# A change to a kernel

A Trainium2 kernel in Tile. Each change is traced through the code before it is run; then its result is given, and at the end why.

## The inputs

From the reference program:

~~~python
D_MODEL = 1024
BATCH = 1
SEQ = 128
DEPTH = 1
DEC_BATCH = 1
DEC_SEQ = 512
PAST_LEN = 128
GRID_W = 64
HEAD_DIM = 64
H_A = 8
H_B = 8
KV_B = 2
G_B = H_B // KV_B
W_A = H_A * HEAD_DIM
W_B = H_B * HEAD_DIM
KV_W_B = KV_B * HEAD_DIM
MIX_WIDTH = W_A + W_B
IN_WIDTH = 3 * W_A + W_B + 2 * KV_W_B
NA_ROWS = 8
NA_COLS = 16
SWA_WINDOW = 128
BLOCK = 128
D_FF = 2816
ROPE_THETA = 10000.0
EPS = 1e-6
NEG_INF = -1e30
kernel_name = 'hybrid_natten_swa_diffusion_step'
_first_inputs = setup_inputs
_narrow_inputs = setup_inputs
~~~

The reference program's inputs, by name, type and shape:

~~~text
x_prompt: float32 [1, 128, 1024]
x_sample: float32 [1, 512, 1024]
cache_a_k: float32 [1, 1, 128, 8, 64]
cache_a_v: float32 [1, 1, 128, 8, 64]
cache_b_k: float32 [1, 1, 128, 2, 64]
cache_b_v: float32 [1, 1, 128, 2, 64]
c: float32 [1, 1024]
c_ctx: float32 [1024]
w_mod: float32 [1, 1024, 6144]
b_mod: float32 [1, 6144]
g_mix_pre: float32 [1, 1024]
g_mix_post: float32 [1, 1024]
g_ffn_pre: float32 [1, 1024]
g_ffn_post: float32 [1, 1024]
w_in: float32 [1, 1024, 2304]
rpb_a: float32 [1, 8, 15, 31]
sink_b: float32 [1, 2, 4]
g_grp_a: float32 [1, 512]
g_grp_b: float32 [1, 512]
w_out: float32 [1, 1024, 1024]
w_up: float32 [1, 1024, 5632]
conv_w: float32 [1, 3, 5632]
conv_b: float32 [1, 5632]
w_down: float32 [1, 2816, 1024]
~~~

## The kernel

This version passes the check below. Parts that the changes do not touch are left out, as marked.

~~~python
from contextlib import ExitStack
import concourse.bass as bass
import concourse.tile as tile
from concourse import mybir
from concourse._compat import with_exitstack
from concourse.masks import make_identity
F32 = mybir.dt.float32
F32R = mybir.dt.float32r
ACTF = mybir.ActivationFunctionType
ALU = mybir.AluOpType
AX = mybir.AxisListType
D = 1024
KD = 8
# ... lines 14 to 16 left out
NF = 22
# ... lines 18 to 29 left out
):
# ... lines 31 to 50 left out
    ws_ = ctx.enter_context(tc.tile_pool(name="ws", bufs=1))
    wr_ = ctx.enter_context(tc.tile_pool(name="wr", bufs=2))
    pp_ = ctx.enter_context(tc.tile_pool(name="p", bufs=8))
    fp_ = ctx.enter_context(tc.tile_pool(name="fp", bufs=2))
    qp_ = ctx.enter_context(tc.tile_pool(name="q", bufs=2))
    pt_ = ctx.enter_context(tc.tile_pool(name="pt", bufs=6))
    sm_ = ctx.enter_context(tc.tile_pool(name="sm", bufs=24))
    dr_ = ctx.enter_context(tc.tile_pool(name="dr", bufs=1, space=bass.MemoryType.DRAM))
    psx = ctx.enter_context(ExitStack())
    psg = psx.enter_context(tc.tile_pool(name="psg", bufs=2, space=bass.MemoryType.PSUM))
    pss = psx.enter_context(tc.tile_pool(name="pss", bufs=2, space=bass.MemoryType.PSUM))
    pst = psx.enter_context(tc.tile_pool(name="pst", bufs=2, space=bass.MemoryType.PSUM))
    pso = psx.enter_context(tc.tile_pool(name="pso", bufs=2, space=bass.MemoryType.PSUM))
    def const(shape, name, dt=F32):
        return cp_.tile(shape, dt, tag=name, name=name)
# ... lines 66 to 75 stand in the diff
        return fp_.tile(shape, dt, tag="fp", name=name)
    def QT(shape, name, dt=F32):
        return qp_.tile(shape, dt, tag="q", name=name)
    def PT(shape, name, dt=F32):
        return pt_.tile(shape, dt, tag="pt", name=name)
    def SM(shape, name):
        return sm_.tile(shape, F32, tag="sm", name=name)
    PSB = {"g": psg, "s": pss, "t": pst, "o": pso}
    def PS(kind, name):
        return PSB[kind].tile([128, 512], F32, tag=kind, name=name)
    def f(ap):
        return ap.bitcast(F32)
    def act(out, in_, func=ACTF.Copy, **kw):
        return nc.scalar.activation(out=out, in_=in_, func=func, **kw)
    def tt(out, a, b, op, eng=None):
        return (eng or nc.vector).tensor_tensor(out=out, in0=a, in1=b, op=op)
    def ts(out, a, s1, s2, op0, op1=None, eng=None):
        e = eng or nc.vector
        if op1 is None:
# ... lines 95 to 98 left out
    def split(hi, lo, src):
        act(hi, src)
        tt(lo, src, f(hi), ALU.subtract)
    def mm(out, l, r, start, stop, **kw):
        return nc.tensor.matmul(out, l, r, start=start, stop=stop, skip_group_check=True, **kw)
    def mm3(out, lh, ll, rh, rl, start, stop):
        mm(out, lh, rh, start, False)
        mm(out, lh, rl, False, False)
        mm(out, ll, rh, False, stop)
# ... lines 108 to 111 left out
    cpad = const([128, KD, 32], "cpad")
    G1 = const([128, KD, 2], "G1")
    S1 = const([128, KD, 2], "S1")
    G2 = const([128, KD, 2], "G2")
    S2 = const([128, KD, 2], "S2")
# ... lines 117 to 126 left out
    def rstd(ss, n, name):
        v = SM([128, 1], name + "v")
        ts(v, ss, 1.0 / n, EPS, ALU.mult, ALU.add, eng=nc.gpsimd)
        r = SM([128, 1], name + "r")
        tt(r, v, nhalf, ALU.pow, eng=nc.gpsimd)
# ... lines 132 to 142 left out
    rp = FP([8, 15, 31], "rp")
    rows1 = FP([128, 128], "rows1")
    xp_ = [PT([128, 2, D], f"xs{t}") for t in range(3)]
# ... lines 146 to 162 left out
    def load_rows(n):
        for _ in range(n):
            src, dst = rows.pop(0)
# ... lines 166 to 173 left out
    rpx_ = PT([8, 2, 15, PW], "rpx")
# ... lines 175 to 179 left out
    scr = dr_.tile([2, 16, 120, PW], F32, name="scr")
    ftab = dr_.tile([2, 16, 120 * 32], F32, name="ftab")
# ... lines 182 to 187 left out
    def load_wm(k):
        t = wm[k] = U([128, 2, KD, 128], f"wm{k}")
        for i in range(2):
            o = i * D + k * 128
            nc.sync.dma_start(out=t[:, i], in_=wmod[:, o:o + 128].rearrange("(k p) f -> p k f", p=128))
    def load_vw(st):
        w = WS([128, 2, 512], "vw")
# ... lines 195 to 205 left out
    def load_ftab():
        for v in range(2):
            sv = scr[v, 0]
            nc.sync.dma_start(
                out=ftab[v].rearrange("q (a k) -> q a k", k=32),
                in_=bass.AP(tensor=sv.tensor, offset=sv.offset + 15, ap=[[120 * PW - 1, 16], [PW, 120], [1, 32]]),
            )
    traw = {}
    def load_traw(h):
        traw[h] = t = PB([128, 2, 256], f"traw{h}")
# ... lines 216 to 239 left out
    hH = [U([128, 4, T], "hH0", F32R), None]
    hL = [U([128, 4, T], "hL0", F32R), None]
    xnT = [U([128, 4, T], f"xnT{i}") for i in range(2)]
    def x_norm(t):
        junk = wr_.tile([128, D], F32R, tag="wh", name="junk")
        ss = SM([128, 1], "ssx")
        act(junk, xt[t], ACTF.Square, accum_out=ss)
        r = rstd(ss, D, "rx")
        ts(xt[t], xt[t], r, None, ALU.mult)
    def x_trans(t, kbs=(0, 1)):
        for kb in kbs:
            ps = PS("st"[kb], "pxs")
            for i in range(4):
                k = kb * 4 + i
                nc.tensor.transpose(ps[:, i * 128:i * 128 + 128], xt[t][:, k * 128:k * 128 + 128], ident)
            dst = xnT[kb][:, :, t * 128:t * 128 + 128]
            src = ps.rearrange("p (k t) -> p k t", k=4)
            if kb:
# ... lines 258 to 261 left out
    for t in range(1, 5):
# ... lines 263 to 265 left out
        if t == 2:
            ps = PS("o", "psr1")
            nc.tensor.transpose(ps[:, 0:16], rows1[0:16, :], ident[0:16, 0:16])
            nc.vector.tensor_copy(T1[:, 0:16], ps[:, 0:16])
            for t_, o in ((0, W_CC), (1, W_C)):
                act(cpad[:, :, t_], T1[:, o:o + 8], ACTF.Silu)
        x_trans(t - 1)
    def rows_mod():
        ps = PS("o", "psr1")
        nc.tensor.transpose(ps[:, 0:72], rows1[0:72, :], ident[0:72, 0:72])
        nc.vector.tensor_copy(T1[:, 16:72], ps[:, 16:72])
    def rows_late():
        ps = PS("o", "psr1")
        nc.tensor.transpose(ps[:, 0:32], rows1[96:128, :], ident[96:128, 96:128])
        nc.vector.tensor_copy(T1[:, 72:104], ps[:, 0:32])
        for o, n in ((W_GF, 8), (W_GMP, 16)):
            ts(T1[:, o:o + n], T1[:, o:o + n], D ** 0.5, None, ALU.mult, eng=nc.gpsimd)
        ts(nsink, sink, -1.0, None, ALU.mult, eng=nc.gpsimd)
    class Stream:
        def __init__(self, srcs):
            self.srcs, self.w, self.s, self.nl, self.ns, self.nt = srcs, {}, {}, 0, 0, 0
        def load(self):
            if self.nl < len(self.srcs):
                w = self.w[self.nl] = WS([128, KD, 128], "wst", 1 if self.nl == 0 else 0)
                for o, n, f0 in self.srcs[self.nl]:
                    nc.sync.dma_start(
                        out=w[:, :, o:o + n], in_=win[:, f0:f0 + n].rearrange("(k p) f -> p k f", p=128))
                self.nl += 1
        def split(self):
            if self.ns < len(self.srcs):
                wh = wr_.tile([128, KD, 128], F32R, tag="wh", name="wh")
                wl = wr_.tile([128, KD, 128], F32R, tag="wl", name="wl")
                w = self.w.pop(self.ns)
                act(wh, w)
                if self.ns:
                    tt(wl, w, f(wh), ALU.subtract, eng=nc.vector if self.ns < 3 else nc.gpsimd)
                else:
                    for s_, e in ((slice(0, 4), nc.vector), (slice(4, 8), nc.gpsimd)):
                        tt(wl[:, s_], w[:, s_], f(wh[:, s_]), ALU.subtract, eng=e)
                self.s[self.ns] = (wh, wl)
                self.ns += 1
                if self.ns > 1:
                    self.load()
        def take(self):
            self.nt += 1
            return self.s.pop(self.nt - 1)
# ... lines 312 to 315 left out
    def ada_mm(ps_, chunks, c0, n):
        for k in range(KD):
            g = k % 4
            nc.tensor.matmul(
                ps_[32 * g:32 * g + 32, c0:c0 + n], cpad[:, k, :], chunks(k),
                start=(k < 4), stop=(k >= 4), tile_position=(0, 32 * g), skip_group_check=True,
            )
    hx = PT([128, 2, KD, 128], "hx", F32R)
    hxH, hxL = hx[:, 0], hx[:, 1]
    def hh(k, lo, s):
        return (hL if lo else hH)[k // 4][:, k % 4, s]
    pv_ = [None] * 5
    vwt = {}
    VS = [slice(512, 640), None, slice(64, 192), slice(192, 320), slice(320, 448)]
    VO = (0, 2, 3, 4, 1)
    mps = {}
    def ada_a(k, i):
        if i == 0:
            mps[k] = PS("o", "psada")
        ada_mm(mps[k], lambda j: wm[k][:, i, j, :], 128 * i, 128)
        if i == 1:
            m = PB([128, 512], "m_sb")
            act(m[:, 0:256], mps[k][:, 0:256])
            mps[k] = m
    def ada_c(k):
        ps_ = PS("s", "pscol")
        m = mps[k]
        for i in range(2):
            nc.tensor.matmul(ps_[:, 2 * i:2 * i + 2], m[:, i * 128:i * 128 + 128], sel[:, 0:2], start=True, stop=True)
        bb = lambda i: T1[:, W_MODT + 8 * i + k:W_MODT + 8 * i + k + 1].to_broadcast([128, 2])
        tt(S1[:, k, :], ps_[:, 0:2], bb(0), ALU.add)
        tmp = SM([128, 2], "gtmp")
        tt(tmp, ps_[:, 2:4], bb(1), ALU.add)
        ts(G1[:, k, :], tmp, 1.0, T1[:, W_GM + k:W_GM + k + 1], ALU.add, ALU.mult)
    def vw_split(st):
        wh = wr_.tile([128, 2, 512], F32R, tag="wh", name="vwh")
        wl = wr_.tile([128, 2, 512], F32R, tag="wl", name="vwl")
        for j in (slice(0, 1), slice(1, 2)) if st == 0 else (slice(0, 2),):
            act(wh[:, j], vw[st][:, j])
            tt(wl[:, j], vw[st][:, j], f(wh[:, j]), ALU.subtract, eng=nc.gpsimd)
        vwt[st] = (wh, wl)
    def hidden(k):
        kb, kk = k // 4, k % 4
        if k == 4:
            hH[1] = U([128, 4, T], "hH1", F32R)
            hL[1] = U([128, 4, T], "hL1", F32R)
        hf = QT([128, T], "hf")
        for c_, t_ in ((slice(512, 640), 0), (slice(0, 512), 1)):
            g_, s_ = G1[:, k, t_:t_ + 1], S1[:, k, t_:t_ + 1]
            act(hH[kb][:, kk, c_], xnT[kb][:, kk, c_], ACTF.Identity, scale=g_, bias=s_)
            ts(hf[:, c_], xnT[kb][:, kk, c_], g_, s_, ALU.mult, ALU.add)
        tt(hL[kb][:, kk, :], hf, f(hH[kb][:, kk, :]), ALU.subtract)
        for hx, hs in ((hxH, hH[kb]), (hxL, hL[kb])):
            nc.gpsimd.tensor_copy(hx[:, k, 0:64], f(hs[:, kk, 448:512]))
            nc.gpsimd.tensor_copy(hx[:, k, 64:128], f(hs[:, kk, 0:64]))
    def va_mm(t, k):
        wh, wl = vwt[k // 2]
        l_ = (hxH[:, k, :], hxL[:, k, :]) if t == 1 else (hh(k, 0, VS[t]), hh(k, 1, VS[t]))
        mm3(pv_[t], l_[0], l_[1], wh[:, k % 2, :], wl[:, k % 2, :], k == 0, k == KD - 1)
    CC = {}
    def load_cc(p):
        cc = CC[p] = FP([128, 3, 128], "cc")
# ... lines 378 to 391 left out
    for t, kd in zip(VO, "ggost"):
        pv_[t] = PS(kd, "psv")
    for k in range(KD - 1):
        for j, t in enumerate(VO):
            va_mm(t, k)
            if j == 1:
                ada_c(k + 1)
                hidden(k + 1)
                if k == 6:
                    stream.split()
# ... lines 402 to 423 left out
    def tab_ops(h, perm_engs):
        if h % 2 == 0:
            tp = PT([128, 2, 896], f"tab{h}")
# ... lines 427 to 429 left out
        def perm(n, o, v, j0, nj, p0, p1):
            def run():
                b_ = traw[h][p0:p1, v, :]
                src = bass.AP(tensor=b_.tensor, offset=b_.offset + 7 * 32 + j0 * 8,
                              ap=[list(b_.ap[0]), [8, nj], [-32, 8], [1, 8]])
                dst = tb[p0:p1, o:o + nj * 64].rearrange("p (j r c) -> p j r c", r=8, c=8)
                e = perm_engs[n % len(perm_engs)]
                act(dst, src) if e is nc.scalar else e.tensor_copy(dst, src)
# ... lines 438 to 447 left out
    def wtile(src, f0):
        w = WS([128, KD, 128], "wst")
        nc.sync.dma_start(out=w, in_=src[:, f0:f0 + 128].rearrange("(k p) f -> p k f", p=128))
        wh = wr_.tile([128, KD, 128], F32R, tag="wh", name="wh")
        wl = wr_.tile([128, KD, 128], F32R, tag="wl", name="wl")
        split(wh, wl, w)
        return wh, wl
    def splits(*parts):
        for h_, l_, s_ in parts:
            act(h_, s_)
        for h_, l_, s_ in parts:
            tt(l_, s_, f(h_), ALU.subtract)
# ... lines 460 to 464 left out
    def tgemm(w, ch):
        wh, wl = w
        ps_ = PS("g", "psg")
        s_ = slice(ch * 320, ch * 320 + 320)
        sd = side_gen(ps_[:, 320:450], m128)
        yield next(sd, 0.0)
        for k in range(KD):
            mm3(ps_[:, 0:320], wh[:, k, :], wl[:, k, :], hh(k, 0, s_), hh(k, 1, s_), k == 0, k == KD - 1)
            if k == 1:
                flush()
            if ch and k == 3 and stream.nt > 1:
                stream.split()
            yield 0.41 + (next(sd, 0.0) if k in (2, 7) else 0.0)
        pend.append(lambda: next(sd, 0.0))
        return ps_
    RW = [slice(0, 64), slice(64, 128)]
# ... lines 481 to 485 left out
    def k_ctx(kt, src, step, cnt):
# ... lines 487 to 489 left out
        split(dst(0), dst(1), src.unsqueeze(1).to_broadcast([128, cnt, 128]))
    def prompt_k_out(kp, dst):
        pt = PS("t", "pst")
        nc.tensor.transpose(pt[:, 0:128], kp, ident)
        ko = FP([128, 128], "ko")
# ... lines 495 to 497 left out
    def qk_gen(p):
        q = QT([128, 2, T], f"q{p}", F32R)
        if p:
            load_cc(p)
        cc = CC.pop(p)
        w = stream.take()
        ps0 = yield from tgemm(w, 0)
        pend.append(lambda: split(q[:, 0, 0:320], q[:, 1, 0:320], ps0[:, 0:320]))
        ps1 = yield from tgemm(w, 1)
        pend.append(lambda: split(q[:, 0, 320:640], q[:, 1, 320:640], ps1[:, 0:320]))
# ... lines 508 to 515 left out
        pt = PS("t", "pst")
# ... lines 517 to 527 left out
    def soft1(ps_, W, tab, hd=None):
# ... lines 529 to 559 left out
    def o_put(o, N, dH, dL, view, t0, n, ss, then=None):
# ... lines 561 to 574 left out
        ps_ = PS("o", "psst")
# ... lines 576 to 641 left out
    def prompt_job(qkt, ko, V, dst, n, ss, sk, then=None):
        t_ = []
        def job():
            q, kt = qkt()
            hv = [PS("s", "psS") for _ in range(2)]
            scores(hv, q, slice(512, 640), kt, ko, 128)
# ... lines 648 to 653 left out
            if sk is not None:
                tt(nm, nm, nsink[:, sk:sk + 5:4], ALU.min)
            pb = PB([128, 512], "P")
# ... lines 657 to 660 left out
            if sk is not None:
                es = SM([128, 2], "es2")
                tt(es, nm, sink[:, sk:sk + 5:4], ALU.add)
                act(es, es, ACTF.Exp)
            yield
            if sk is not None:
                tt(sm, sm, es, ALU.add)
# ... lines 668 to 672 left out
            pst_ = PS("t", "psT")
# ... lines 674 to 676 left out
            t = PB([128, 2, 256], "pt", F32R)
            t_.append(t)
            act(t[:, 0, :], pst_[:, 0:256])
            yield
            tt(t[:, 1, :], pst_[:, 0:256], f(t[:, 0, :]), ALU.subtract)
            yield
        def fin():
            t = t_[0]
            ob = PS("o", "psO")
            for e in range(2):
                cs_ = slice(e * 128, e * 128 + 128)
                pv_mm(ob, [(cs_, V(e), t[:, 0, cs_], t[:, 1, cs_])])
            yield 0.0
            o = PB([128, 512], "o32")
# ... lines 691 to 695 left out
    def stat(ss, dst):
        v = SM([128, 5], "stv")
        ts(v, ss, 1.0 / 512, EPS, ALU.mult, ALU.add, eng=nc.gpsimd)
        tt(dst, v, nhalf.to_broadcast([128, 5]), ALU.pow, eng=nc.gpsimd)
    m128 = T2[:, 0:128]
    sides = []
    def side_load(i=1):
        if sides and sides[0][1] is None:
            cb = sides[0][0]
            w = sides[0][1] = WS([128, KD, 128], "wms", i)
            nc.sync.dma_start(
                out=w, in_=wmod[:, cb * 128:cb * 128 + 128].rearrange("(k p) f -> p k f", p=128))
    def side_gen(ps_, m_, ahead=True):
        if not sides:
            return
        cb, w = sides.pop(0)
        what, k = cb // 8, cb % 8
        ada_mm(ps_, lambda k_: w[:, k_, :], 0, 128)
        yield 0.5
        act(m_, ps_[:, 0:128])
# ... lines 716 to 718 left out
        nc.tensor.matmul(ps_[:, 128:130], m_, sel[:, 0:2], start=True, stop=True, skip_group_check=True)
        yield 0.11
        bb = T1[:, W_MODT + cb:W_MODT + cb + 1].to_broadcast([128, 2])
        if what == 3:
            tt(S2[:, k, :], ps_[:, 128:130], bb, ALU.add)
        else:
            tmp = SM([128, 2], "gtmp")
            tt(tmp, ps_[:, 128:130], bb, ALU.add)
            if what == 4:
                ts(G2[:, k, :], tmp, 1.0, T1[:, W_GF + k:W_GF + k + 1], ALU.add, ALU.mult)
            else:
                gc = (W_GMP if what == 2 else W_GFP) + k
                ts((G1 if what == 2 else S1)[:, k, :], tmp, T1[:, gc:gc + 1], None, ALU.mult)
# ... lines 732 to 734 left out
    def fill_run(us, last=None):
        carry[0] += us
        while fill and carry[0] > 0:
            try:
                d = next(fill[0][1])
                if d is None:
                    break
                carry[0] -= d
            except StopIteration:
                name = fill.pop(0)[0]
                if last is not None and name == last:
# ... lines 746 to 748 left out
    class Pipe:
        p2 = p1 = cur = (None, None)
        fins = []
        def step(self):
            for x in list(self.fins):
                d = next(x[0], None)
                if d is None:
# ... lines 756 to 758 left out
        def slot(self, pre, nxt, fin, us):
            j2, f2 = self.p2
            j1 = self.p1[0]
# ... lines 762 to 782 left out
            for fn in bg[:4]:
                bg.pop(0)()
            fill_run(us / 2)
            self.p2, self.p1, self.cur = self.p1, self.cur, (nxt, fin)
# ... lines 787 to 790 left out
    def put_vb(t, src):
        d = (vb1 if t < 3 else vb2)[:, t % 3, :, :].rearrange("p h (s d) -> p h s d", s=2)
        split(d[:, :, 0, :], d[:, :, 1, :], src.rearrange("p (h d) -> p h d", h=2))
    def rope(src, o, n, dH, dL):
        mask = [i ^ 16 for i in range(32)]
        rx = FP([128, 2, 320], "rx")
# ... lines 797 to 800 left out
        tt(x_, x_, sh, ALU.add)
        js = slice(o // 64, (o + n) // 64)
        split(jview(dH)[:, js], jview(dL)[:, js], x_.rearrange("p (j r c) -> p j r c", r=8, c=8))
    def kb_gen():
        nonlocal kvU, kbt, vb1, vb2, cs
        cs_t = PT([128, 1664], "cs")
# ... lines 807 to 809 left out
        kvU = U([128, 2576], "kvU", F32R)
        kbt = kvU[:, 0:1792].rearrange("p (e c) -> p e c", e=2)
        vb1 = kvU[:, 1792:2560].rearrange("p (t h d) -> p t h d", t=3, h=2)
        kx = FP([128, 640], "kx")
# ... lines 814 to 821 left out
        p1 = yield from tgemm(w, 1)
        vb2 = U([128, 3, 2, 128], "vb2", F32R)
        pt = PS("t", "pstb")
        nc.tensor.transpose(pt[:, 0:128], ccb[:, 0], ident)
        def last():
            rope(p1[:, 0:192], 320, 192, dH, dL)
            split(kbt[:, 0, 768:896], kbt[:, 1, 768:896], p1[:, 192:320])
            nc.vector.tensor_copy(kbp, p1[:, 192:320])
# ... lines 830 to 833 left out
    def vb_gen():
        w = stream.take()
        vbT = FP([128, T], "vbT")
        vv = jview(vbT[:, 0:512])
        p0 = yield from tgemm(w, 0)
        pend.append(lambda: act(vv[:, 0:5], p0[:, 0:320].rearrange("p (j r c) -> p j r c", j=5, r=8)))
        p1 = yield from tgemm(w, 1)
        def a():
            act(vv[:, 5:8], p1[:, 0:192].rearrange("p (j r c) -> p j r c", j=3, r=8))
            act(vbT[:, 512:640], p1[:, 192:320])
            pend.append(b)
        def b():
            pt = PS("t", "pstb")
# ... lines 847 to 849 left out
        def c_(pt):
            for t in range(4):
                put_vb(1 + t, pt[:, t * 128:t * 128 + 128])
            pt2 = PS("t", "pstb")
            nc.tensor.transpose(pt2[:, 0:128], vbT[:, 512:640], ident)
            pend.append(lambda: d_(pt2))
        def d_(pt2):
            put_vb(0, pt2[:, 0:128])
            vbo = FP([128, 128], "vbo")
# ... lines 859 to 862 left out
    def qb_gen(g):
        q = QB[g] = QT([128, 2, T], f"qb{g}", F32R)
# ... lines 865 to 868 left out
        p1 = yield from tgemm(w, 1)
        def last():
            rope(p1[:, 0:192], 320, 192, dH, dL)
            split(q[:, 0, 512:640], q[:, 1, 512:640], p1[:, 192:320])
# ... lines 873 to 876 left out
    def window_jobs(g):
        pts = [None, None]
        def tile_job(t):
            q = QB[g]
            ks, W = KB[t]
            ps2 = [PS("s", "psS") for _ in range(2)]
            scores(ps2, q, slice(128 * t, 128 * t + 128), kbt, ks, W)
# ... lines 884 to 889 left out
            pst2 = [PS("t", "psT") for _ in range(2)]
            for kv in range(2):
                for n, c0 in enumerate(TW[t]):
                    if c0 is not None:
# ... lines 894 to 896 left out
            if t == 0:
                for kv in range(2):
                    al = U if g == 3 and kv else PT
# ... lines 900 to 906 left out
            for kv in range(2):
                for a, b in rs:
                    lH, lL = (x[:, 4 * t + a:4 * t + b, :] for x in pts[kv])
                    tt(lL, pc[kv][:, a:b, :], f(lH), ALU.subtract)
            yield
        def fin():
            o = PB([128, 512], "o32")
            for kv in range(2):
                ob = PS("o", "psO")
                B = lambda a, b, n: tuple(x[:, a:b:n, :] for x in pts[kv])
                pv_mm(ob, [
                    (slice(0, 512), vbt(5, kv), *B(0, 16, 4)),
                    (slice(0, 256), vbt(1, kv), *B(2, 6, 3)),
                    (slice(0, 384), vbt(2, kv), *B(3, 10, 3)),
                    (slice(128, 512), vbt(3, kv), *B(7, 14, 3)),
                    (slice(256, 512), vbt(4, kv), *B(11, 15, 3)),
# ... lines 923 to 929 left out
    def load_wo(grp, half, i, pool=None, ws=None):
        if pool is None:
            t = U([128, 2, 2, 512], "wo", F32R)
            H, L = t[:, 0], t[:, 1]
        else:
            H, L = (pool.tile([128, 2, 512], F32R, tag=g_, name="wo" + g_) for g_ in ("wh", "wl"))
        fs = slice(half * 512, half * 512 + 512)
        raw = []
        def load():
            w = WS([128, 2, 512], "wo", ws)
            raw.append(w)
# ... lines 941 to 949 left out
        def put(j, lo):
            kk = 2 * i + j
            gcol = T1[:, (W_GB if grp else W_GA) + kk:(W_GB if grp else W_GA) + kk + 1]
            if lo:
                stt(L[:, j], raw[0][:, j], gcol, f(H[:, j]), ALU.mult, ALU.subtract)
            else:
                act(H[:, j], raw[0][:, j], scale=gcol)
        return (H, L), [load] + [lambda j=j, lo=lo: put(j, lo) for j in range(2) for lo in range(2)]
# ... lines 958 to 960 left out
    Y = {}
    drained = []
    wa = {}
    def wa_gen(half):
        yield 0.0
        for t in range(5):
            if half == 0 and t % 2 == 0:
                while t == 4 and not drained:
                    yield None
                y2 = PT([128, 2, D], f"Y{t}")
                Y[t], Y[t + 1] = y2[:, 0], y2[:, 1]
            ps_ = PS("g", "psya")
            sl = slice(t * 128, t * 128 + 128)
            for k in range(4):
                mm3(ps_, oa[0][:, k, sl], oa[1][:, k, sl], *(x[:, k % 2] for x in wa[half, k // 2]), k == 0, k == 3)
# ... lines 976 to 978 left out
            pend.append(lambda t=t, ps_=ps_: act(Y[t][:, half * 512:half * 512 + 512], ps_, scale=rA[:, t:t + 1]))
    Vt = [U([128, 5, 4, 2, 64], f"V{i}", F32R) for i in range(2)]
    def v_put(t):
# ... lines 982 to 984 left out
        if t == 0:
            vo = FP([128, 512], "vo")
# ... lines 987 to 992 left out
    stream.split()
# ... lines 994 to 1008 left out
    oa = [U([128, 4, T], f"oa{i}", F32R) for i in range(2)]
    ob_ = []
    def pre_natten(p):
        def run():
# ... lines 1013 to 1019 left out
            else:
                fill.append(("kb", kb_gen()))
# ... lines 1022 to 1024 left out
    def pre_window(g):
        def run():
            fill_run(1e9)
            for _ in range(4 if g == 0 else 1):
                flush()
            if g == 0:
                ob_.extend(U([128, 4, T], f"ob{i}", F32R) for i in range(2))
            if g == 2:
                wa[0, 0], ops = load_wo(0, 0, 0, wr_, 0)
                bg.extend(ops)
            if g == 3:
                wa[0, 1], ops = load_wo(0, 0, 1, wr_, 0)
# ... lines 1037 to 1045 left out
    slots = []
# ... lines 1047 to 1062 left out
                pre = lambda: stat(ssA, rA)
            slots.append((pre, job, fin, us))
            pre = None
        slots.append((None, *prompt_job(
            lambda g=g: (QB[g], kbt), 768, lambda kv: vbt(0, kv),
            lambda g=g: [o[:, g, 0:128] for o in ob_], g, ssB, g), us))
    for sl in slots:
        pipe.slot(*sl)
    for n in range(9):
        if n == 3:
            drained.append(1)
        pipe.slot(None, None, None, 2.0)
    fill.append(("wa1", wa_gen(1)))
# ... lines 1076 to 1086 stand in the diff
                        cols[:, half * 4 + i, t_:t_ + 1].to_broadcast([128, 128]), ident)
                o_ = gt[:, t_, half * 512:half * 512 + 512]
                if half:
                    act(o_, ps_)
                else:
                    nc.vector.tensor_copy(o_, ps_)
        return gt[:, 0], gt[:, 1]
    gg1 = load_gate(G1, "gga")
    wb = {}
    for half in range(2):
        for i in range(2):
            wb[half, i], ops = load_wo(1, half, i)
            run_ops(ops)
    h2H = [U([128, 4, 644], f"h2H{i}", F32R) for i in range(2)]
    h2L = [U([128, 4, 644], f"h2L{i}", F32R) for i in range(2)]
    PADS = (128, 641, 642, 643)
    for h_ in h2H + h2L:
        for o in PADS:
            nc.vector.memset(f(h_[:, :, o:o + 1]), 0.0)
    TO = [0, 129, 257, 385, 513]
# ... lines 1107 to 1112 stand in the diff
        srcs = (conv_w[0, 0], conv_w[0, 1]) if i == 0 else (conv_w[0, 2], conv_b[0])
        for j in range(2):
            nc.sync.dma_start(out=rows[j * 44:j * 44 + 44, :], in_=srcs[j].rearrange("(a b) -> a b", b=128))
        ps = PS("s", "psr2")
        nc.tensor.transpose(ps[:, 0:88], rows[0:88, :], ident[0:88, 0:88])
        nc.vector.tensor_copy(T2[:, i * 88:i * 88 + 88], ps[:, 0:88])
    xrp = [PT([128, 2, D], "xr") for _ in range(2)] + [None]
    xr = {}
    def load_x(t):
        if xrp[t // 2] is None:
            xrp[t // 2] = PT([128, 2, D], "xr")
        xr[t] = xrp[t // 2][:, t % 2, :]
        nc.sync.dma_start(out=xr[t], in_=(xp if t == 0 else xs[(t - 1) * 128:t * 128, :]))
    def rsq(a, b, name):
        v = SM([128, 1], name + "v")
        ts(v, a, b, D * EPS, ALU.add, ALU.add, eng=nc.gpsimd)
        r = SM([128, 1], name + "r")
        tt(r, v, nhalf, ALU.pow, eng=nc.gpsimd)
        return r
    ss2, xns = {}, {}
    HV = [slice(0, 512), slice(512, 1024)]
    pj = {}
    def p_mm(t, half):
        sl = slice(t * 128, t * 128 + 128)
        ps_ = pj[t, half] = PS("gso"[(2 * t + half) % 3], "psyb")
        for k in range(4):
            mm3(ps_, ob_[0][:, k, sl], ob_[1][:, k, sl], *(x[:, k % 2] for x in wb[half, k // 2]), k == 0, k == 3)
    def p_y(t, half):
        if half == 0:
            ss2[t] = SM([128, 2], "ssy")
        yh = Y[t][:, HV[half]]
        stt(yh, pj.pop((t, half)), rB[:, t:t + 1], yh, ALU.mult, ALU.add)
    def p_sq(t, half):
        jk = PB([128, 512], "jk")
        act(jk, Y[t][:, HV[half]], ACTF.Square, accum_out=ss2[t][:, half:half + 1])
    def p_z(t, half):
        yh = Y[t][:, HV[half]]
        tt(yh, yh, gg1[0 if t == 0 else 1][:, HV[half]], ALU.mult, eng=(nc.vector if half else nc.gpsimd))
    def p_r(t):
        ry[t] = rsq(ss2[t][:, 0:1], ss2[t][:, 1:2], "ry")
    def p_x(t):
        stt(Y[t], Y[t], ry[t], xr[t], ALU.mult, ALU.add)
    def p_sx(t):
# ... lines 1156 to 1161 stand in the diff
    ry = {}
    FG = []
    def p_T(t):
        for kb in range(2):
            pt = PS("t", "psh2")
            if t > 2:
                hf = FG[kb][:, :, TO[t]:TO[t] + 128]
            else:
                hf = PB([128, 512], "h2f").rearrange("p (k t) -> p k t", k=4)
            hfs[t, kb] = pt, hf
            for kk in range(4):
                k = kb * 4 + kk
                nc.tensor.transpose(pt[:, kk * 128:kk * 128 + 128], xns[t][:, k * 128:k * 128 + 128], ident)
    def p_h(t, kb, kks, dve=False):
        pt, hf = hfs[t, kb]
        ty = 0 if t == 0 else 1
        for kk in kks:
            k = kb * 4 + kk
            ks = slice(kk * 128, kk * 128 + 128)
            if dve:
                ts(hf[:, kk], pt[:, ks], G2[:, k, ty:ty + 1], S2[:, k, ty:ty + 1], ALU.mult, ALU.add)
            else:
                act(hf[:, kk], pt[:, ks], ACTF.Identity, scale=G2[:, k, ty:ty + 1], bias=S2[:, k, ty:ty + 1])
    def p_s(t, kb, lo):
        hv = hfs[t, kb][1]
        h_, l_ = (x[kb][:, :, TO[t]:TO[t] + 128] for x in (h2H, h2L))
        if lo:
            tt(l_, hv, f(h_), ALU.subtract)
        else:
            act(h_, hv)
    def p_e(t):
        h0, h1 = (hfs[t, kb][1] for kb in range(2))
# ... lines 1194 to 1206 stand in the diff
        p_h(t, 1, (0, 1))
        p_s(t, 1, 0)
    wu, wraw = {}, {}
    def up_w(fi, gv, early=False, part=0):
        f0 = (gv * NF + fi) * 128
        if early and part == 0:
            wraw[fi, gv] = WS([128, KD, 128], "wst")
            nc.sync.dma_start(out=wraw[fi, gv], in_=wup[:, f0:f0 + 128].rearrange("(k p) f -> p k f", p=128))
        elif early:
            if part == 1:
                u = PT([128, 2, KD, 128], "wu", F32R)
                wu[fi, gv] = u[:, 0], u[:, 1]
            h_, l_ = wu[fi, gv]
            if part == 1:
                act(h_, wraw[fi, gv])
            else:
                tt(l_, wraw[fi, gv], f(h_), ALU.subtract)
        else:
            wu[fi, gv] = wtile(wup, f0)
    up = {}
    raw = {}
    def up_mm(fi, gv, ch, bank=None):
        wh, wl = wu[fi, gv]
        cs_ = (C1, C2)[ch]
        if bank is None:
            bank = PS("g" if (fi, gv, ch) == (1, 1, 0) else "gsot"[(2 * fi + gv) % 4], "psu")[:, 0:HC]
        up[fi, gv, ch] = bank
        for k in range(KD):
            mm3(bank, wh[:, k, :], wl[:, k, :], h2H[k // 4][:, k % 4, cs_], h2L[k // 4][:, k % 4, cs_],
                k == 0, k == KD - 1)
    def up_ev(fi, gv, ch):
        if (fi, gv) not in raw:
            if fi == 0:
                raw[fi, gv] = FP([128, 644], "raw")
            else:
                if gv == 0:
                    raw["q"] = QT([128, 2, 644], "raw1")
                raw[fi, gv] = raw["q"][:, gv]
        act(raw[fi, gv][:, (C1, C2)[ch]], up.pop((fi, gv, ch)))
    cvs = {}
    def conv_a(fi, gv, src):
        fo = gv * NF + fi
        if fi not in cvs:
            cvs[fi] = QT([128, 2, 642], "cv")
        act(cvs[fi][:, gv], src[:, 0:642], ACTF.Identity, scale=T2[:, 44 + fo:45 + fo], bias=T2[:, 132 + fo:133 + fo])
    def conv_d(fi, gv, src):
        fo = gv * NF + fi
        o_ = cvs[fi][:, gv]
        stt(o_[:, 1:642], src[:, 0:641], T2[:, fo:fo + 1], o_[:, 1:642], ALU.mult, ALU.add)
        stt(o_[:, 0:641], src[:, 1:642], T2[:, 88 + fo:89 + fo], o_[:, 0:641], ALU.mult, ALU.add)
    def silu(fi):
        act(cvs[fi][:, 0], cvs[fi][:, 0], ACTF.Silu)
    def gate_mul(fi):
        cv = cvs.pop(fi)
        tt(cv[:, 0], cv[:, 0], cv[:, 1], ALU.mult)
        nc.sync.dma_start(out=aD[fi], in_=cv[:, 0])
    for t in range(4):
        load_x(t)
    for gv in range(2):
# ... lines 1266 to 1270 left out
    def side_next():
        for x in sides:
            if x[1] is None:
                x[1] = WS([128, KD, 128], "wms")
# ... lines 1275 to 1278 left out
    def tick():
        tn[0] += 1
        for g_ in list(act_sides):
            if next(g_, None) is None:
                act_sides.remove(g_)
        if sides and len(act_sides) < 2 and tn[0] > 7:
            g_ = side_gen(PS("gso"[len(sides) % 3], "psada"), PB([128, 128], "m2"), False)
            act_sides.append(g_)
            next(g_)
# ... lines 1288 to 1290 left out
    def p_hs(t):
        p_h(t, 0, range(4))
        p_h(t, 1, (2, 3), True)
        p_s(t, 0, 0)
        p_s(t, 0, 1)
    p_mm(0, 0)
    p_y(0, 0)
    p_sq(0, 0)
    p_z(0, 0)
    for t in range(5):
        p_mm(t, 1)
        if t == 4:
# ... lines 1303 to 1310 stand in the diff
            if t > 2:
                tick()
        p_y(t, 1)
# ... lines 1314 to 1319 stand in the diff
            p_hl1(t - 2)
        p_x(t)
        if t == 4:
            break
        tick()
        if t > 2:
            tick()
        if 1 < t < 4:
            p_s(t - 2, 1, 1)
            p_e(t - 2)
        p_mm(t + 1, 0)
        p_y(t + 1, 0)
# ... lines 1332 to 1347 left out
            load_x(4)
    up_w(1, 0, True, 1)
    up_w(1, 0, True, 2)
    p_sx(4)
    tick()
    up_mm(0, 1, 0)
    tick()
    p_T(3)
    p_n(4)
    up_w(1, 1, True, 1)
    p_hs(3)
    tick()
# ... lines 1360 to 1369 stand in the diff
    p_hl1(4)
    p_s(4, 1, 1)
    up_ev(0, 1, 0)
    up_mm(1, 1, 0)
    p_e(4)
    up_ev(1, 0, 0)
    up_ev(1, 1, 0)
    psx.close()
# ... lines 1378 to 1432 stand in the diff
    J = [(0, 191), (191, HC)]
# ... lines 1434 to 1443 stand in the diff
    B11, B21, B22 = (h2H[0], h2L[0], C1), (h2H[1], h2L[1], C1), (h2H[1], h2L[1], C2)
    T1_, T2_, T3_, T4_ = (*TF, C2), (*TF, C1), (*TG, C2), (*TG, C1)
# ... lines 1446 to 1556 stand in the diff
            act(jk, pd[t], ACTF.Square, accum_out=ssd[half][t])
            if half == 0:
                if t % 4 == 0:
                    y0t.append(PT([128, 4, 512], f"y0{t // 4}"))
                tt(y0t[t // 4][:, t % 4], pd[t], g_, ALU.mult)
                return
            r = rsq(ssd[0][t], ssd[1][t], "rd")
            yb = PB([128, 512], "yb")
            tt(yb, pd[t], g_, ALU.mult)
            dst = yp if t == 0 else ys[(t - 1) * 128:t * 128, :]
            for h_, y_ in enumerate((y0t[t // 4][:, t % 4], yb)):
                stt(Y[t][:, HV[h_]], y_, r, Y[t][:, HV[h_]], ALU.mult, ALU.add)
                nc.sync.dma_start(out=dst[:, HV[h_]], in_=Y[t][:, HV[h_]])
        wk = []
        for kk in range(11):
            w = WS([128, 2, 512], "wd")
            nc.sync.dma_start(
                out=w, in_=wdn[kk * 256:kk * 256 + 256, fs].rearrange("(k p) f -> p k f", p=128))
            wh = wr_.tile([128, 2, 512], F32R, tag="wh", name="wdh")
# ... lines 1576 to 1590 stand in the diff
                for j in range(2):
                    down(t, wk[kk], 2 * kk + j, j)
            fin(t)
def _consts():
    import numpy as np
    pos = np.zeros((2, 512), np.float32)
    n = 0
    for j in range(8):
        for r in range(8):
            for cc in range(8):
                pos[0, n] = r
                pos[1, n] = j * 8 + cc
# ... lines 1603 to 1628 left out
def kernel(**inputs):
# ... lines 1630 to 1637 left out
    for name in _INS + _CONST:
        a = _np.ascontiguousarray(consts[name] if name in consts else inputs[name])
        arrays[f"in_{name}_dram"] = a
        args.append(nc.dram_tensor(f"in_{name}_dram", a.shape, _mybir.dt.from_np(a.dtype), kind="ExternalInput").ap())
    for i, (shape, dtype) in enumerate(_OUTS):
        dt = _mybir.dt.from_np(_np.dtype(dtype))
        args.append(nc.dram_tensor(f"out_{i}_dram", shape, dt, kind="ExternalOutput").ap())
# ... lines 1645 to 1648 left out
~~~

## The check

Each version is built for the chip and then run in the instruction-level simulator with its race detector on. The run must end, and the outputs must be finite and agree with the reference within bounds. A version can fail by a data race, a semaphore race, a deadlock, NaN or inf, wrong values, a read of memory that it has not written, or a refusal by the build. The simulator fills memory that was never written with NaN and refuses most reads of bytes that still belong to an earlier tile. Tile gives a tile its slot at its first write; tiles of one tag take their slots in the order in which the code first writes them, while other ready work may be reordered; a deadlock over slots is found when the kernel is built. The race detector takes semaphore waits and drains, with what follows from them, as order. Queue order serves between TensorE's matmuls and transposes, except in the row-tile case below; on another engine it does not order a compute instruction's write after an earlier compute instruction's read, whatever the distance. It also counts as data races, when nothing orders them, two engines on one PSUM bank and 32-partition quadrant, reads included; two matmuls from different row tiles of one tiling mode into one bank and quadrant; and two Pool instructions in which different Q7 cores both read or both write the same 16 partitions, the cores being counted from each operand's start partition. A wait on an engine's compute instruction covers its earlier compute instructions. Most reads of SBUF or PSUM bytes last written under another tensor's name are refused, padding included.

## Change 1, to the kernel above

~~~diff
--- before.py
+++ after.py
@@ -66,10 +66,10 @@
     def U(shape, name, dt=F32):
         return up_.tile(shape, dt, tag="u", name=name)
     wsn = [0]
-    def WS(shape, name, i=None):
+    def WS(shape, name, i=None, dt=F32):
         if i is None:
             i = wsn[0] = 1 - wsn[0]
-        return ws_.tile(shape, F32, tag=f"ws{i}", name=name)
+        return ws_.tile(shape, dt, tag=f"ws{i}", name=name)
     def PB(shape, name, dt=F32):
         return pp_.tile(shape, dt, tag="p", name=name)
     def FP(shape, name, dt=F32):
@@ -1076,11 +1076,11 @@
     fill_run(1e9)
     flush()
     stat(ssB, rB)
-    def load_gate(cols, name):
+    def load_gate(cols, name, bank=None):
         gt = PT([128, 2, D], name)
         for t_ in range(2):
             for half in range(2):
-                ps_ = PS("s", "psgt") if name == "gga" else pmm.tile([128, 512], F32, tag="m", name="psgt")
+                ps_ = PS("s", "psgt") if bank is None else bank[:, half * 512:half * 512 + 512]
                 for i in range(4):
                     nc.tensor.transpose(
                         ps_[:, i * 128:i * 128 + 128],
@@ -1107,6 +1107,7 @@
     HC = 322
     C1, C2 = slice(0, HC), slice(HC, 2 * HC)
     hD = dr_.tile([2, 128, 4, 644], F32, name="hD")
+    yD = dr_.tile([5, 128, D], F32, name="yD")
     aD = dr_.tile([NF, 128, 642], F32, name="aD")
     for i in range(2):
         rows = PB([128, 128], "rows2")
@@ -1156,6 +1157,7 @@
         xns[t] = QT([128, D], "xn")
         act(xns[t], Y[t], ACTF.Square, accum_out=ss2[t][:, 0:1])
         ry[t] = rsq(ss2[t][:, 0:1], zero, "rx1")
+        nc.gpsimd.dma_start(out=yD[t], in_=Y[t])
     def p_n(t):
         ts(xns[t], Y[t], ry[t], None, ALU.mult)
     hfs = {}
@@ -1194,13 +1196,13 @@
         tt(h1, h1, h0, ALU.subtract, eng=nc.gpsimd)
         if t < 3:
             for kb, h_ in enumerate((h0, h1)):
-                nc.sync.dma_start(out=hD[kb, :, :, TO[t]:TO[t] + 128], in_=h_)
+                nc.gpsimd.dma_start(out=hD[kb, :, :, TO[t]:TO[t] + 128], in_=h_)
     def fg_load():
         for kb in range(2):
             t_ = U([128, 4, 644], f"fg{kb}")
             FG.append(t_)
-            for o in PADS:
-                nc.gpsimd.memset(t_[:, :, o:o + 1], 0.0)
+            for o, n in ((128, 1), (641, 3)):
+                nc.gpsimd.memset(t_[:, :, o:o + n], 0.0)
             for a, b in ((0, 128), (129, 385)):
                 nc.sync.dma_start(out=t_[:, :, a:b], in_=hD[kb, :, :, a:b])
     def p_hl1(t):
@@ -1303,8 +1305,6 @@
             for gv in range(2):
                 up_w(1, gv, True)
             p_s(2, 1, 1)
-            p_e(2)
-            fg_load()
             up_mm(0, 0, 0)
         if t < 4:
             tick()
@@ -1314,6 +1314,9 @@
         p_sq(t, 1)
         p_z(t, 1)
         p_r(t)
+        if t == 4:
+            p_e(2)
+            fg_load()
         if t > 0:
             p_n(t - 1)
         if 1 < t < 4:
@@ -1360,10 +1363,10 @@
     p_hl1(3)
     up_w(1, 1, True, 2)
     p_s(3, 1, 1)
-    p_e(3)
     up_mm(1, 0, 0)
     while act_sides:
         tick()
+    p_e(3)
     up_ev(0, 0, 0)
     p_T(4)
     p_hs(4)
@@ -1378,55 +1381,57 @@
     def pool2(name, bufs):
         return psx.enter_context(
             tc.tile_pool(name=name, bufs=bufs, space=bass.MemoryType.PSUM, reuse_waits="tile"))
-    pzx, pyy, pmm = pool2("pzx", 2), pool2("pyy", 2), pool2("pmm", 2)
-    ZS, XS = slice(512 - HC, 512), slice(512, 512 + HC)
+    pzx, pyy = pool2("pzx", 2), pool2("pyy", 2)
+    LS, RS = slice(512 - HC, 512), slice(512, 512 + HC)
+    LR = slice(512 - HC, 512 + HC)
     def zx():
         return pzx.tile([128, 1024], F32, tag="zx", name="zx")
-    R, SA, SB, OA, OSA, OSB, OC, ZX, YY, VV = ({} for _ in range(10))
+    def yy():
+        return pyy.tile([128, 1024], F32, tag="y", name="yy")
+    R, S_, OA, OSA, OSB, OC, ZX, YY, SV = ({} for _ in range(9))
     def r_load(u):
+        if u >= NF:
+            return
         R[u] = PT([128, 2, KD, 128], "wraw")
         for gv in range(2):
             f0 = (gv * NF + u) * 128
             nc.sync.dma_start(out=R[u][:, gv], in_=wup[:, f0:f0 + 128].rearrange("(k p) f -> p k f", p=128))
     def sums(u):
+        if u >= NF:
+            return
         r = R[u]
         a11, a12, a21, a22 = r[:, 0, 0:4], r[:, 0, 4:8], r[:, 1, 0:4], r[:, 1, 4:8]
-        b = SB[u] = WS([128, KD, 128], "sb", 0)
-        a = SA[u] = WS([128, KD, 128], "sa", 1)
+        s_ = S_[u] = PT([128, 2, KD, 128], "wsum")
         g = nc.gpsimd
-        tt(b[:, 0:4], a21, a22, ALU.add, eng=g)
-        tt(a[:, 0:4], a11, a21, ALU.subtract, eng=g)
-        tt(a[:, 4:8], b[:, 0:4], a11, ALU.subtract, eng=g)
-        tt(b[:, 4:8], a12, a[:, 4:8], ALU.subtract, eng=g)
-    def wr2(n):
-        return [wr_.tile([128, n, 128], F32R, tag=g_, name="o" + g_) for g_ in ("wh", "wl")]
+        tt(s_[:, 0, 0:4], a21, a22, ALU.add, eng=g)
+        tt(s_[:, 1, 0:4], a11, a21, ALU.subtract, eng=g)
+        tt(s_[:, 1, 4:8], s_[:, 0, 0:4], a11, ALU.subtract, eng=g)
+        tt(s_[:, 0, 4:8], a12, s_[:, 1, 4:8], ALU.subtract, eng=g)
     def u2():
         t_ = U([128, 2, KD, 128], "ou", F32R)
         return t_[:, 0], t_[:, 1]
-    def hi(o, src):
-        act(o[0], src)
     def lo(o, src):
         tt(o[1], src, f(o[0]), ALU.subtract)
     def a_hi(u):
         OA[u] = u2()
-        hi(OA[u], R[u][:, 0])
+        act(OA[u][0], R[u][:, 0])
     def a_lo(u):
         lo(OA[u], R[u][:, 0])
     def c_hi(u):
-        OC[u] = wr2(4)
-        hi(OC[u], R[u][:, 1, 4:8])
+        OC[u] = [PB([128, 4, 128], "oc", F32R) for _ in range(2)]
+        act(OC[u][0], R[u][:, 1, 4:8])
     def c_lo(u):
         lo(OC[u], R[u][:, 1, 4:8])
     def sa_hi(u):
-        OSA[u] = wr2(KD)
-        hi(OSA[u], SA[u])
+        OSA[u] = [wr_.tile([128, KD, 128], F32R, tag=g_, name="o" + g_) for g_ in ("wh", "wl")]
+        act(OSA[u][0], S_[u][:, 1])
     def sa_lo(u):
-        lo(OSA[u], SA[u])
+        lo(OSA[u], S_[u][:, 1])
     def sb_hi(u):
-        OSB[u] = u2()
-        hi(OSB[u], SB[u])
+        OSB[u] = u2() if u % 2 else [WS([128, KD, 128], "osb", i, F32R) for i in range(2)]
+        act(OSB[u][0], S_[u][:, 0])
     def sb_lo(u):
-        lo(OSB[u], SB[u])
+        lo(OSB[u], S_[u][:, 0])
     F_, G_ = FG
     TF = [U([128, 4, 644], f"tf{i}", F32R) for i in range(2)]
     TG = [U([128, 4, 644], f"tg{i}", F32R) for i in range(2)]
@@ -1434,10 +1439,9 @@
     def t_sums(j):
         a, b = J[j]
         p1, p2 = slice(a, b), slice(HC + a, HC + b)
-        g = nc.gpsimd
-        tt(F_[:, :, p2], F_[:, :, p2], F_[:, :, p1], ALU.subtract, eng=g)
-        tt(F_[:, :, p1], F_[:, :, p1], G_[:, :, p2], ALU.add, eng=g)
-        tt(G_[:, :, p1], G_[:, :, p1], G_[:, :, p2], ALU.subtract, eng=g)
+        tt(F_[:, :, p2], F_[:, :, p2], F_[:, :, p1], ALU.subtract)
+        tt(F_[:, :, p1], F_[:, :, p1], G_[:, :, p2], ALU.add)
+        tt(G_[:, :, p1], G_[:, :, p1], G_[:, :, p2], ALU.subtract)
     def t_hl(t_, src, cs_):
         act(t_[0][:, :, cs_], src[:, :, cs_])
         tt(t_[1][:, :, cs_], src[:, :, cs_], f(t_[0][:, :, cs_]), ALU.subtract)
@@ -1446,111 +1450,111 @@
     def prod(out, o, k0, b, start=False):
         for k in range(4):
             mm3(out, o[0][:, k0 + k], o[1][:, k0 + k], b[0][:, k, b[2]], b[1][:, k, b[2]], start and k == 0, k == 3)
-    def tail_x(u):
-        src = ZX.pop(u)[:, 512 - HC:512 + HC]
-        conv_a(u, 0, src)
-        conv_d(u, 0, src)
-    def tail_v(u):
-        src = VV.pop(u)
-        conv_a(u, 1, src)
-        conv_d(u, 1, src)
+    def src(u, gv):
+        return raw[u, gv] if u < 2 else (ZX, YY)[gv][u][:, LR]
     def unit(u):
         n, p = u + 1, u - 1
         more, first = n < NF, u == 2
-        ZX[u] = zx()
-        YY[u] = pyy.tile([128, 512], F32, tag="y", name="yy")
-        VV[u] = FP([128, 644], "vv")
-        z, x, y = ZX[u][:, ZS], ZX[u][:, XS], YY[u][:, 0:HC]
+        ZX[u], YY[u] = zx(), yy()
+        z, x, y = ZX[u][:, LS], ZX[u][:, RS], YY[u][:, LS]
         prod(x, OA[u], 0, B11, True)
+        if first:
+            conv_d(0, 1, src(0, 1))
+            conv_d(0, 0, src(0, 0))
+            silu(0)
+        else:
+            tt(YY[p][:, RS], ZX[p][:, RS], SV.pop(p)[:, C2], ALU.add)
+        conv_a(p, 1, src(p, 1))
+        act(z, x)
+        sb_hi(u)
         if not first:
-            tail_v(p)
-        act(z, x)
+            conv_d(p, 1, src(p, 1))
+        prod(y, OSA[u], 0, T3_, True)
+        c_hi(u)
+        SV[u] = FP([128, 644], "sv")
+        act(SV[u][:, C2], y)
+        sb_lo(u)
+        sums(u + 2)
+        c_lo(u)
+        r_load(u + 3)
+        if not first:
+            prod(ZX[p][:, RS], OSB.pop(p), 4, B22)
         if more:
             a_hi(n)
             a_lo(n)
-        if not first:
-            prod(ZX[p][:, XS], OSB.pop(p), 4, B22)
-            tail_x(p)
-        sb_hi(u)
-        prod(y, OSA[u], 0, T3_, True)
-        act(VV[u][:, C2], y)
+        if first:
+            conv_d(p, 1, src(p, 1))
+            gate_mul(0)
+        conv_a(p, 0, src(p, 0))
+        conv_d(p, 0, src(p, 0))
         prod(x, OSA.pop(u), 4, T2_)
-        sb_lo(u)
-        if not first:
-            silu(p)
-            gate_mul(p)
-        act(VV[u][:, C1], x)
-        prod(y, OC.pop(u), 0, T4_)
+        act(SV[u][:, C1], x)
+        prod(z, OA.pop(u), 4, B21)
         if more:
-            sums(n)
-        prod(z, OA.pop(u), 4, B21)
-        tt(VV[u][:, C1], YY.pop(u)[:, 0:HC], VV[u][:, C1], ALU.add)
-        if more:
-            c_hi(n)
-            c_lo(n)
             sa_hi(n)
             sa_lo(n)
-        if u + 2 < NF:
-            r_load(u + 2)
+        silu(p)
+        gate_mul(p)
+        prod(y, OC.pop(u), 0, T4_)
+        tt(y, y, SV[u][:, C1], ALU.add)
         prod(x, OSB[u], 0, T1_)
-        tt(VV[u][:, C2], x, VV[u][:, C2], ALU.add)
-    zz = [zx() for _ in range(2)]
-    for gv in range(2):
-        up_mm(0, gv, 1, zz[gv][:, ZS])
     r_load(2)
     t_sums(0)
     t_hl(TG, G_, slice(HC, HC + 191))
+    for gv in range(2):
+        up_mm(0, gv, 1, zx()[:, LS])
     t_sums(1)
+    sums(2)
+    t_hl(TG, G_, slice(HC + 191, 2 * HC))
     for gv in range(2):
         up_ev(0, gv, 1)
-    t_hl(TG, G_, slice(HC + 191, 2 * HC))
-    zz = [zx() for _ in range(2)]
-    for gv in range(2):
-        up_mm(1, gv, 1, zz[gv][:, ZS])
-    sums(2)
+    r_load(3)
     t_hl(TF, F_, C1)
-    t_hl(TG, G_, C1)
-    t_hl(TF, F_, C2)
+    gg2 = load_gate(S1, "ggb", yy())
+    up_mm(1, 0, 1, yy()[:, LS])
+    up_mm(1, 1, 1, zx()[:, LS])
     a_hi(2)
     a_lo(2)
+    t_hl(TG, G_, C1)
     sa_hi(2)
     sa_lo(2)
-    c_hi(2)
-    c_lo(2)
+    t_hl(TF, F_, C2)
+    sums(3)
+    r_load(4)
     for gv in range(2):
         up_ev(1, gv, 1)
-    r_load(3)
-    for u in range(2):
-        for gv in range(2):
-            conv_a(u, gv, raw[u, gv])
-            conv_d(u, gv, raw[u, gv])
-        silu(u)
-        gate_mul(u)
+    for gv in (1, 0):
+        conv_a(0, gv, src(0, gv))
     for u in range(2, NF):
         unit(u)
-        if u == 8:
-            gg2 = load_gate(S1, "ggb")
     p = NF - 1
-    prod(ZX[p][:, XS], OSB.pop(p), 4, B22)
-    tail_v(p)
-    tail_x(p)
+    tt(YY[p][:, RS], ZX[p][:, RS], SV.pop(p)[:, C2], ALU.add)
+    prod(ZX[p][:, RS], OSB.pop(p), 4, B22)
+    for gv in (1, 0):
+        conv_a(p, gv, src(p, gv))
+        conv_d(p, gv, src(p, gv))
     silu(p)
     gate_mul(p)
     psx.close()
     pdd = pool2("pdd", 8)
     manual.close()
     y0t = []
+    ah = {}
     ssdc = const([128, 10], "ssdc")
     ssd = [[ssdc[:, half * 5 + t:half * 5 + t + 1] for t in range(5)] for half in range(2)]
     for half in range(2):
         fs = slice(half * 512, half * 512 + 512)
         pd = [pdd.tile([128, 512], F32, tag="d", name=f"psd{half}{t}") for t in range(5)]
-        ah = {}
+        if half:
+            for t in range(0, 5, 2):
+                y2 = PT([128, 2, D], f"x1{t}")
+                for i in range(min(2, 5 - t)):
+                    Y[t + i] = y2[:, i]
+                    nc.sync.dma_start(out=Y[t + i], in_=yD[t + i])
         def down(t, wk, f0, j):
-            aH, aL = ah[f0 // 4]
-            i = f0 % 4
+            aH, aL = (ah[f0 // 2][:, h_] for h_ in range(2))
             sl = slice(TO[t], TO[t] + 128)
-            mm3(pd[t], aH[:, i, sl], aL[:, i, sl], wk[0][:, j, :], wk[1][:, j, :], f0 == 0, f0 == NF - 1)
+            mm3(pd[t], aH[:, j, sl], aL[:, j, sl], wk[0][:, j, :], wk[1][:, j, :], f0 == 0, f0 == NF - 1)
         def fin(t):
             g_ = gg2[0 if t == 0 else 1][:, fs]
             jk = PB([128, 512], "jk2")
@@ -1576,15 +1580,17 @@
             wl = wr_.tile([128, 2, 512], F32R, tag="wl", name="wdl")
             split(wh, wl, w)
             wk.append((wh, wl))
-            u, i2 = kk // 2, 2 * (kk % 2)
-            if i2 == 0:
-                ah[u] = (U([128, 4, 642], "aH", F32R), U([128, 4, 642], "aL", F32R))
-            ar = (QT if half else PT)([128, 2, 642], "ar")
-            nc.sync.dma_start(out=ar, in_=aD[2 * kk:2 * kk + 2].rearrange("j p t -> p j t"))
-            split(ah[u][0][:, i2:i2 + 2, :], ah[u][1][:, i2:i2 + 2, :], ar)
+            if half == 0:
+                ar = PT([128, 2, 642], "ar")
+                nc.sync.dma_start(out=ar, in_=aD[2 * kk:2 * kk + 2].rearrange("j p t -> p j t"))
+                ah[kk] = U([128, 2, 2, 642], "a", F32R)
+                split(ah[kk][:, 0], ah[kk][:, 1], ar)
             if kk < 10 - half:
+                if kk == 1 and half == 0:
+                    for j in range(2):
+                        down(4, wk[0], j, j)
                 for j in range(2):
-                    for t in range(5):
+                    for t in range(5 if kk or half else 4):
                         down(t, wk[kk], 2 * kk + j, j)
         for t in range(5):
             for kk in range(10 - half, 11):
~~~

### Trace

1. Hunks in order:
   - `WS` gains a dtype (tags ws0/ws1).
   - `load_gate` takes a PSUM `bank`.
   - New DRAM tile `yD`, written in `p_sx` from the gpsimd queue.
   - `p_e` stores to `hD` move to gpsimd, and the `fg_load` pads become two memsets.
   - `p_e(2)`, `fg_load()` and `p_e(3)` move later.
   - PSUM pool `pmm` goes; `pyy` tiles grow to 1024 columns.
   - `R`, `S_` and `ggb` share tag pt (6 slots). `OC` moves to tag p, even `OSB` to ws0/ws1, and `SV` is in tag fp.
   - `t_sums` moves to VectorE, and the unit loop is reordered.
   - In the down phase `ah` is kept over both halves, `Y` is reloaded from `yD`, and t=4 is delayed for kk=0.

2. PSUM space. `pzx` is 2 × 1024 fp32 = 4 banks and `pyy` 2 × 1024 = 4 banks, 8 in total. The `pdd` pool of 8 opens only after `psx.close()`. It fits exactly.

3. Regions. HC = 322, so LS = 190..512 (bank 0 of the tile), RS = 512..834 (bank 1) and LR = 190..834, 644 columns. Each matmul stays in one bank. `src(u, gv)` reads LR columns 0..642, all of them written: ZX by z and x, YY by y and by `tt(YY[p][:, RS], ...)`.

4. Is the accumulation onto `act(z, x)` sound? `prod(z, OA.pop(u), 4, B21)` has no start, and the Trainium skill's PSUM page says ScalarE writes leave the written bits alone. So LS in both zx slots must already have its bits set. `up_mm(0, gv, 1, zx()[:, LS])` runs for gv 0 and 1 and covers both slots; the evacuations come later in the code. `up_mm(1, 1, 1, ...)` sets the same columns again. `prod(x, ..., True)` clears only bank 1 of the tile. So z adds, as intended. For y, `prod(y, OSA[u], 0, T3_, True)` starts the group, and the later `OC` product adds to it.

5. Values. With P1 = A11·B11 in x, z becomes P1 + A12·B21. SV[C2] keeps y after the OSA product; x then takes OSA·T2 and SV[C1] copies it. y plus OC·T4 plus SV[C1] is the old VV[C1]. x then takes OSB·T1. At the next unit `tt(YY[p][:, RS], ZX[p][:, RS], SV.pop(p)[:, C2], ALU.add)` stands before `prod(ZX[p][:, RS], OSB.pop(p), 4, B22)`, so the old VV[C2] value is formed before x moves on. `sums` keeps the formulas with b in `S_[:, 0]` and a in `S_[:, 1]`. `sa_hi` reads index 1 and `sb_hi` index 0, which matches.

6. Operands. Each new VectorE op has at most one PSUM tensor input (`tt(y, y, SV...)`, `tt(YY, ZX, SV)`, and `stt` on LR with an SBUF `o_`), all fp32. GpSimd touches only SBUF in `sums`.

7. PSUM slots. At unit 2, ZX[2] follows three zx tiles whose readers, the `up_ev` calls, all stand earlier. YY[2] follows the gate tile and the `up_mm(1, 0, 1)` tile. In a middle unit 10, ZX[8] and YY[8] had their last reads in unit 9, while ZX[9] and YY[9] stay. Two slots suffice. Engines meeting on one bank do so within one tile, where Tile serializes them.

8. Tag pt, 6 slots. By first write: R2, S2, R3, ggb, S3, R4, after wu(1,0) and wu(1,1). R2, S2, R3 and ggb take slots of Y, gga and xr, whose last reads are past (`p_n(4)`, the `yD` stores, `p_x(4)`). S3 and R4 follow `up_mm(1, *, 1)`, which ends both wu tiles. In unit u the live set is R u..u+2, S u..u+1 and ggb: six. `sums(u + 2)` comes after `sb_lo(u)`, which frees S_u. `r_load(u + 3)` comes after `c_lo(u)`, which frees R_u. At u = 21 both guards return. In the down phase ggb, two y0 and three x1 make six, and `ar` exists only in half 0.

9. Tag q, 2 slots, at the first trip. raw1 and cv0 hold both. `conv_a(1, 1)` first writes cv1, yet `gate_mul(0)` stands after it in the code. Does that deadlock? raw1 cannot free without cv1, so cv0 must free. `gate_mul(0)` needs only `silu(0)` and the two `conv_d(0, ...)`, all before `conv_a(1, 1)`, and it writes no new tile. It is ready work that may be scheduled past the blocked write, and its multiply and store release cv0. No cycle follows. From unit 3 on, `gate_mul(p - 1)` is one unit earlier.

10. Tag fp, 2 slots: raw(0,0) and raw(0,1) end at the `conv_d(0, ...)` calls before SV[2]; afterwards SV[p] is popped at the top of unit u. ws0/ws1: OSB[2] takes both and is popped in unit 3; OSB[4] comes in unit 4. wh/wl: `OSA.pop(u)` stands before `sa_hi(n)`.

11. Tag u. The pool's count is in a left-out line. The old steady loop needed eight tiles (h2, T), with OA[u], OA[n] and one OSB beside them. In the new loop odd u has OA[u], OSB[u], OA[n]; even u has OA[u], OSB[p], and OA[n] comes after the pop. That is again three. `ah` needs 11 tiles of 10272 B.

12. Moved code. `fg_load` follows `p_e(2)` and precedes `p_T(3)`, the first use of FG. Pads 128 and 641..643, loads 0..128 and 129..385, and t = 3 and 4 fill all 644 columns before `t_sums`. `hD` and `yD` are Tile tiles, so loads on sync wait for the gpsimd stores. `p_e(3)` follows `p_s(3, 1, 1)`, which read the unsubtracted values.

13. Is Y correct after its slots are reused? The `yD[t]` store reads Y after `p_x`; `p_n` only reads Y. Half 0 of `fin` does not read Y, and half 1 reads the x1 tiles, loaded for t = 0..4. The calls `p_sx(0..3)` stand in left-out lines, but p_n already needs their `ry`.

14. Down loop. At kk=0, t 0..3 run; at kk=1, `down(4, wk[0], j, j)` runs with f0 = 0 as start, before kk=1's own products. wk[0] and wk[1] fit the two wh/wl slots. The index `ah[f0 // 2]` with j matches the layout [128, 2, 2, 642], and the largest slice ends at 641.

15. `ggb` gate: transposes fill bank 0 and bank 1 of a yy tile, each copied before t_=1 reuses it, ordered by Tile. S1 is finished, as `while act_sides` drains before it.

16. Weighing: nothing found fails. The riskiest access is cv1's slot at unit 2, closed by `gate_mul(0)` being independent of `conv_a(1, 1)`; next is z's written bits, closed by the two `up_mm(0, gv, 1, zx()[:, LS])`. The forecast is a pass, with a small remainder for a slot deadlock.

Verdict before the run: it passes the check (chance of passing: 77 in 100).

### Result

The version deadlocked.

~~~text
DeadlockException: Deadlock detected!
Tile wsum_5336 (needed by I-5337, InstTensorTensor from kernel.py::91) is waiting for a slot of tag 'pt' of pool 'pt' (bufs=6); all of that tag's slots are held by ggb_5198, wraw_5122, wraw_5192, wraw_5285, wsum_5183, wsum_5280.
Tile cv_5312 (needed by I-5313, InstActivation from kernel.py::89) is waiting for a slot of tag 'q' of pool 'q' (bufs=2); all of that tag's slots are held by cv_5290, raw1_5105.
If the tiles on a line above must be live at the same time, raise bufs= for their tag or give some of them another tag.
  line 1651, in kernel: with _tile.TileContext(nc) as tc:
~~~

## Trying a fix

Tag q has two slots, held by raw1_5105 and cv_5290, the tile of `cvs[0]`; the waiting cv_5312 is `cvs[1]`, first written by `conv_a(p, 1, src(p, 1))` in unit 2. The change puts `gate_mul(0)`, the last use of `cvs[0]`, behind that write and behind `conv_d(p, 1, ...)`, which needs it. raw1 cannot free either, since both `conv_a(1, ...)` calls read it. Step 9 trusted reordering to pass the blocked write; the run shows that this was not enough. The pt line likely follows: wsum_5336 is `S_[4]`, and `S_[2]` (wsum_5183) frees only after `sb_hi(2)` and `sb_lo(2)`, which stand behind the blocked write. The repair is to end `cvs[0]` before `cvs[1]` starts. Moving `gate_mul(0)` directly after `silu(0)` does so without another slot; later units already have that order.

~~~diff
--- before.py
+++ after.py
@@ -1463,4 +1463,5 @@
             conv_d(0, 0, src(0, 0))
             silu(0)
+            gate_mul(0)
         else:
             tt(YY[p][:, RS], ZX[p][:, RS], SV.pop(p)[:, C2], ALU.add)
@@ -1485,5 +1486,4 @@
         if first:
             conv_d(p, 1, src(p, 1))
-            gate_mul(0)
         conv_a(p, 0, src(p, 0))
         conv_d(p, 0, src(p, 0))
~~~

With `gate_mul(0)` first, the multiply and store of `cvs[0]` need no later tile, so its slot frees before cv1 is written. Then `sb_hi(2)` and `sb_lo(2)` free wsum_5183 for `S_[4]`, and `c_lo(2)` frees R2 for `r_load(5)`. Recounting pt, fp, ws, wh/wl and both PSUM pools in code order shows no other wait on a later use. No space is added. The remaining risk is a hidden race or the unseen count of tag u. Chance of passing: 83 in 100.

The patched version passed the check.

The pass confirms that freeing `cvs[0]` before cv1's first write cures the fault for the check; the patched version was not run on a chip. Which queue held `gate_mul(0)` back remains unshown. The move keeps the rest of the change and adds no slot. No other printed place shows the same slip.

## Why change 1 failed

The deciding rule is borne out by the run: under `tc.manual_schedule`, a release that stands in its engine's written order behind work that needs a write blocked on a slot is not scheduled past it. The build finds such a deadlock while it orders the instructions.

Before the change, the loop over units 0 and 1 ended each unit with `gate_mul(u)`, ahead of the next unit's `conv_a`, so the slot's release always preceded the next request.

On a chip. The build stops while the instructions are being ordered, so no program exists and nothing reaches a chip.

The trace in hindsight. Step 9 found the place and closed it wrongly: "It is ready work that may be scheduled past the blocked write". That took "may be reordered" for a guarantee that the scheduler would reach `gate_mul(0)`. The check says only that other ready work may move.

The printed order gave the warning. `gate_mul(0)` stands behind `conv_d(p, 1, src(p, 1))` on VectorE, which needs the blocked write, and its store stands behind `r_load(u + 3)` on sync.

Step 8 counted six live pt tiles rightly, but "`sums(u + 2)` comes after `sb_lo(u)`, which frees S_u" holds in code order only; in unit 2 `sb_lo(2)` needs `sb_hi(2)`, which stands behind the blocked ScalarE write. Step 16 named the right access as riskiest and repeated the false closure. Steps 2 and 10 hold.

To carry over. Where `tc.manual_schedule` fixes each engine's order and calls are reordered around a tag whose slots are all held, check that the call releasing a slot stands in code order before the first write that needs it; do not rely on the scheduler to pull a release past work on its engine that waits for that write.
